# A change to a kernel

A Trainium2 kernel in raw Bass. Each change is traced through the code before it is run; then its result is given, and at the end why.

## The inputs

From the reference program:

~~~python
D_MODEL = 1024
BATCH = 1
SEQ = 1024
DEPTH = 1
DEC_BATCH = 8
DEC_SEQ = 4
PAST_LEN = 2048
PAGE_SIZE = 128
HEAD_DIM = 64
A_HEADS = 8
A_WIDTH = A_HEADS * HEAD_DIM
B_HEADS = 8
B_KV_HEADS = 2
B_GROUP = B_HEADS // B_KV_HEADS
B_WIDTH = B_HEADS * HEAD_DIM
B_KV_WIDTH = B_KV_HEADS * HEAD_DIM
MIX_WIDTH = A_WIDTH + B_WIDTH
DECAY_LORA = 64
ICLR_LORA = 64
GATE_LORA = 128
SHIFT_W = 3 * A_WIDTH + DECAY_LORA + ICLR_LORA + GATE_LORA
IN_W = SHIFT_W + B_WIDTH + 2 * B_KV_WIDTH
WINDOW = 128
ATTN_BLOCK = 128
N_GROUPS = 4
EXPERTS_PER_GROUP = 4
N_EXPERTS = N_GROUPS * EXPERTS_PER_GROUP
TOP_K_INNER = 2
EXPERT_FF = 512
MOE_BLOCK = 128
RMS_EPS = 1e-6
LNX_EPS = 64e-5
DECAY_OFFSET = 0.5
kernel_name = "hymba_rwkv7_swa_sink_hiermoe_step"
~~~

The reference program's inputs, by name, type and shape:

~~~text
x_prompt: float32 [1, 1024, 1024]
x_sample: float32 [8, 4, 1024]
state_rwkv: float32 [1, 8, 8, 64, 64]
state_shift: float32 [1, 8, 1792]
cache_win_k: float32 [1, 8, 128, 2, 64]
cache_win_v: float32 [1, 8, 128, 2, 64]
norm_mix_g: float32 [1, 1024]
w_in: float32 [1, 1024, 2560]
mu_shift: float32 [1, 1792]
w_decay0: float32 [1, 512]
w_decay_up: float32 [1, 64, 512]
w_iclr0: float32 [1, 512]
w_iclr_up: float32 [1, 64, 512]
w_gate_up: float32 [1, 128, 512]
k_k: float32 [1, 512]
k_a: float32 [1, 512]
r_k: float32 [1, 8, 64]
lnx_g: float32 [1, 512]
lnx_b: float32 [1, 512]
attn_sink: float32 [1, 8]
attn_norm_g: float32 [1, 512]
w_out: float32 [1, 1024, 1024]
norm_ffn_g: float32 [1, 1024]
w_route_group: float32 [1, 1024, 4]
b_route_group: float32 [1, 4]
w_route_expert: float32 [1, 1024, 16]
b_route_expert: float32 [1, 16]
w_exp_gate: float32 [1, 16, 1024, 512]
w_exp_up: float32 [1, 16, 1024, 512]
w_exp_down: float32 [1, 16, 512, 1024]
norm_final_g: float32 [1024]
~~~

## The kernel

This version passes the check below. Parts that the changes do not touch are left out, as marked.

~~~python
import numpy as np
import concourse.bass as bass
from concourse import mybir
from contextlib import ExitStack
F32 = mybir.dt.float32
I32 = mybir.dt.int32
U8 = mybir.dt.uint8
ALU = mybir.AluOpType
ACT = mybir.ActivationFunctionType
AX = mybir.AxisListType
P = 128
D = 1024
KB = D // P
SEQ = 1024
DB, DT = 8, 4
NS = DB * DT
TOK = SEQ + NS
HD = 64
# ... lines 19 to 21 left out
GRP = BH // BKV
# ... lines 23 to 26 left out
NE = NG * EPG
FF = 512
HP = AH // 2
NT = SEQ // P
W = 1 + SEQ + DB * (DT + 1)
W1 = W - 1
G3 = [(0, 355), (355, 355), (710, 355)]
# ... lines 34 to 40 stand in the diff
NC = SEQ // CH
NB_ = 2
JB = NT // NB_
DECAY = float(np.exp(-0.5))
# ... lines 45 to 48 left out
ORDER = [KK_, VV_, 0, 1, 2, 3, LORA] + [f(hp) for hp in range(HP) for f in (K_, V_, R_)] + [GD]
THIRDS = [(0, 0), (1, 0), (0, 1), (1, 1), (0, 2), (1, 2)] + [(n, g) for n in range(2, 20) for g in range(3)]
ARENA = 20 * W + KB * W + HP * W1 + 15504
# ... lines 52 to 54 left out
kvs_ok cache_in bias_in level_in level_ok sc_ps sc_ok m_ok e_ok p_norm pt_ps pt_ok ob_ps ob_ok gam_ok gamma_ok
rt_ps rt_act rt_dve r_eye rl_ps rl_ok rc_ps rc_ok rg_ps rg_ok ru_ps ru_ok rx_ps rx_ok rxt_ps rxt_ok rm_ps rm_ok
rra_ps re_ok rs_ps rs_ok ryl_ps ryl_ok rsc_ps rsb_ok ryy_ps ry_ok sf_ps sf_ok
sa_pe sa_act sa_dve r_dve r_act r_pe
# ... lines 59 to 66 stand in the diff
    head_ones = (i[:, None] // HD == i[None, :] // HD) * 1.0
    strict = (i[:, None] < i[None, :]) * 1.0
    r, k = i % CH, np.arange(CH)
    m64 = np.concatenate([r[:, None] < k[None, :], r[:, None] <= k[None, :]], axis=1) * 1.0
    eye64 = np.tile(np.eye(HD), (2, 1))
    ones = np.ones((P, P))
# ... lines 73 to 79 stand in the diff
        low = (k[:, None] // (2 * m) == k[None, :] // (2 * m)) & (k[:, None] % (2 * m) >= m) & (k[None, :] % (2 * m) < m)
        levels += [np.tile(low, (2, 1)), np.tile(low.T, (2, 1))]
    level = np.concatenate(levels, axis=1).astype(np.float32)
    slopes = 2.0 ** (-8.0 * np.arange(1, BH + 1) / BH)
    j = np.arange(2 * P)
# ... lines 85 to 88 left out
    j = np.arange(WIN)
    dist = t[:, None] + WIN - j[None, :]
    old = np.where(dist < WIN, dist, -1)
    jb, jt = np.arange(NS) // DT, np.arange(NS) % DT
    new = np.where((b[:, None] == jb) & (jt[None, :] <= t[:, None]), t[:, None] - jt[None, :], -1)
    dist = np.concatenate([old, new], axis=1)
# ... lines 95 to 102 stand in the diff
    ctx = ExitStack()
    with ctx:
        def sem(name):
            return ctx.enter_context(nc.semaphore(name))
        def sb(name, shape, dt=F32):
            return ctx.enter_context(nc.sbuf_tensor(name, shape, dt))
        table = sb("table", [P, sum(TABLE_W.values())])
        at, T = 0, {}
# ... lines 111 to 113 left out
        ident = T["ident"]
# ... lines 115 to 121 left out
        stat = sb("stat", [P, 64])
# ... lines 123 to 129 left out
        def part(at, n):
            assert at + n <= ARENA, (at, n)
            return arena[:, at:at + n]
# ... lines 133 to 208 left out
        NTT = NT + 1
        MX = pT[:, 0:8, 1:1 + TOK]
        X20 = 8 * W
        X2 = part(X20, NTT * D).rearrange("p (t d) -> p t d", t=NTT)
# ... lines 213 to 218 left out
        h2 = part(VM0, 2 * D).rearrange("p (s d) -> p s d", s=2)
        sqj2 = part(F0 + 8192 + D, D)
        h2T = part(VM0 + 2 * D, 2 * D).rearrange("p (s b t) -> p s b t", s=2, b=KB)
        gffn = part(F0 + 8192, D)
        wr20 = part(F0 + 8192 + 2 * D, KB * 20).rearrange("p (b n) -> p b n", b=KB)
        rbias = part(F0 + 8192 + 2 * D + 160, 20)
# ... lines 225 to 232 stand in the diff
        R0 += 2 * CAP
# ... lines 234 to 249 stand in the diff
        eup = [ew[:, n * 12288 + 4096:n * 12288 + 8192].rearrange("p (b f) -> p b f", b=KB) for n in range(2)]
        edown = [ew[:, n * 12288 + 8192:(n + 1) * 12288].rearrange("p (b d) -> p b d", b=FF // P) for n in range(2)]
        XB = CAP - P
        xgA = part(0, 2 * D).rearrange("p (s d) -> p s d", s=2)
        xgB = part(2 * D, 2 * D).rearrange("p (s d) -> p s d", s=2)[0:XB]
        xgT = part(4 * D, 2 * KB * CAP).rearrange("p (s b c) -> p s b c", s=2, b=KB)
        eact = part(4 * D + 2 * KB * CAP, 2 * 4 * CAP).rearrange("p (s f c) -> p s f c", s=2, f=4)
        assert 4 * D + 2 * KB * CAP + 10 * CAP <= X20
        egl = part(4 * D + 2 * KB * CAP + 8 * CAP, 2 * CAP).rearrange("p (s c) -> p s c", s=2)
        Y0 = E0 + 24576
        eyA = part(Y0, 2 * D).rearrange("p (s d) -> p s d", s=2)
        assert Y0 + 2 * D <= F0 + 8192 + 2 * D + 180
# ... lines 262 to 269 stand in the diff
        s = {n: sem(n) for n in SEMS.split()}
        block = ctx.enter_context(nc.Block())
        def last_third(n):
            return n + 4 if n < 2 else 3 * n + 2
        def w_total(n):
# ... lines 275 to 280 stand in the diff
            if i < NT:
                return ap[:, :, 1 + i * P:1 + (i + 1) * P]
            return ap[:, :, 1 + SEQ:W].rearrange("p b (q t) -> p b q t", t=DT + 1)[:, :, :, 1:]
        def row(h):
            return slice(h % 2 * HD, (h % 2 + 1) * HD)
# ... lines 286 to 301 left out
        def alone(eng):
            eng.nop().then_inc(s["passed"], 1)
        @block.sync
        def _(sp):
            sp.dma_start(table[:, :], i["c_table"]).then_inc(s["consts"], 16)
            def load_x(t):
                if t >= 4:
                    sp.wait_ge(s["hT_ps"], 2 * (t - 3))
                src = i["x_prompt"][0, t * P:(t + 1) * P, :] if t < NT else i["x_sample"].rearrange("b t d -> (b t) d")
                sp.dma_start(xt[0:toks(t), t % 4, :], src).then_inc(s[f"x{t % 4}"], 16)
# ... lines 312 to 314 left out
            for n, k in zip(VECS, VEC_ROWS):
                dst = vecs_rows[at:at + k, :]
                src = i[n]
                if n == "r_k":
                    src = src[0].rearrange("(a b) d -> a (b d)", b=2)
                elif n == "attn_norm_g":
                    src = src[0].rearrange("(kv g d) -> g kv d", kv=2, g=GRP)
                    dst = dst.rearrange("g (kv d) -> g kv d", kv=2)
                else:
                    src = src[0].rearrange("(a b) -> a b", b=P)
                sp.dma_start(dst, src).then_inc(s["vecs_in"], 16)
                at += k
            def load_w(n):
                if n >= 3:
                    sp.wait_ge(s["p_ps"], last_third(n - 3) + 1)
                pos = ORDER[n]
                dst = wr[:, n % 3]
                src = i["w_in"][0].rearrange("(b p) c -> p b c", p=P)
                if Q_ <= pos < Q_ + GRP:
                    for kv in range(BKV):
                        c = SHIFT_W + HD * (kv * GRP + pos - Q_)
                        sp.dma_start(dst[:, :, kv * HD:(kv + 1) * HD], src[:, :, c:c + HD]).then_inc(s[f"w{n % 3}"], 16)
                else:
                    c = SRC_BLOCK[pos] * P
                    sp.dma_start(dst, src[:, :, c:c + P]).then_inc(s[f"w{n % 3}"], 16)
# ... lines 340 to 351 left out
            for dst, src in ((kc, "cache_win_k"), (vc, "cache_win_v")):
                sp.dma_start(dst, i[src][0].rearrange("b k v d -> k b (v d)")).then_inc(s["cache_in"], 16)
# ... lines 354 to 356 left out
            sp.dma_start(sinkb, i["attn_sink"].to_broadcast([P, BH])).then_inc(s["bias_in"], 16)
            for kv in range(BKV):
                sp.dma_start(sinks[:, kv:kv + 1], sink[kv * GRP:(kv + 1) * GRP][:, None, None].to_broadcast([GRP, NS, 1])).then_inc(s["bias_in"], 16)
# ... lines 360 to 363 left out
            sp.dma_start(o["cache_win_v_prompt"][0, 0].rearrange("t v d -> t (v d)"), vtok[:, NT - 1, :]).then_inc(s["win_out"], 16)
            for n, (dst, src) in enumerate((("cache_win_k_sample", "cache_win_k"), ("cache_win_v_sample", "cache_win_v"))):
                flat = lambda ap: ap[0].rearrange("b t v d -> b t (v d)")
                sp.dma_start(flat(o[dst])[:, 0:WIN - DT, :], flat(i[src])[:, DT:, :]).then_inc(s["win_out"], 16)
                sp.dma_start(flat(o[dst])[:, WIN - DT:, :], kvnew[:, n * P:(n + 1) * P]).then_inc(s["win_out"], 16)
# ... lines 369 to 414 left out
            sp.dma_start(X2[:, 0:NT, :], i["x_prompt"][0].rearrange("(t p) d -> p t d", p=P)).then_inc(s["x2_in"], 16)
            sp.dma_start(X2[0:NS, NT, :], i["x_sample"].rearrange("b t d -> (b t) d")).then_inc(s["x2_in"], 16)
            sp.dma_start(gffn, i["norm_ffn_g"].to_broadcast([P, D])).then_inc(s["g_in"], 16)
            sp.dma_start(gfin, i["norm_final_g"][None, :].to_broadcast([P, D])).then_inc(s["g_in"], 16)
            sp.dma_start(wr20[:, :, 0:NG], i["w_route_group"][0].rearrange("(b p) n -> p b n", p=P)).then_inc(s["g_in"], 16)
            sp.dma_start(wr20[:, :, NG:NG + NE], i["w_route_expert"][0].rearrange("(b p) n -> p b n", p=P)).then_inc(s["g_in"], 16)
            sp.dma_start(rbias[:, 0:NG], i["b_route_group"].to_broadcast([P, NG])).then_inc(s["g_in"], 16)
            sp.dma_start(rbias[:, NG:NG + NE], i["b_route_expert"].to_broadcast([P, NE])).then_inc(s["g_in"], 16)
# ... lines 423 to 436 stand in the diff
            rounds = sp.value_load(nround[0:1, 0:1], min_val=1, max_val=ROUNDS)
            with sp.Fori(0, ROUNDS) as r:
                with sp.If(rounds > r):
# ... lines 440 to 442 left out
                    with sp.Fori(1, NE // 2) as q:
                        for a in range(2):
                            sp.wait_ge(s["ya_ps"], 3 * (NE * r + 2 * q + a) - 3)
# ... lines 446 to 457 stand in the diff
        G512 = [(0, 512), (512, 512), (1024, NS)]
        def y_of(hp, n):
            return YT[hp][:, n * 512:(n + 1) * 512] if n < 2 else yS[:, hp, :]
# ... lines 461 to 466 left out
        def _(pe):
# ... lines 468 to 470 left out
            pe.transpose(ps[:, 7, 0:nv], vecs_rows[:, :], ident[0:nv, 0:nv]).then_inc(s["vec_ps"], 1)
# ... lines 472 to 503 left out
            def lora(hp):
                c = slice(hp * P, (hp + 1) * P)
                if hp == 0:
# ... lines 507 to 510 left out
                    pe.wait_ge(s["ob_ok"], NT)
# ... lines 512 to 705 left out
            def product(b, bank, lhs, rhs):
                for h in range(2 * JB):
                    for e in range(2):
                        last = pe.matmul(ps[row(e), 4 * b + bank, h * CH:(h + 1) * CH], lhs(e, h), rhs(e, h), start=True, stop=True)
                return last
# ... lines 711 to 898 left out
            pe.matmul(ps[:, 7, NTT * NE:2 * NTT * NE], T["ones"], rt_["OHs"], start=True, stop=True).then_inc(s["r_pe"], 1)
            def turn(g, a, first):
                pe.wait_ge(s[f"xg{a}"], 16 * g + (32 - 16 * a))
                for j in range(2):
                    if not first:
                        pe.wait_ge(s["xa_ok"], 2 * g + (j - 1))
                    for k in range(4):
                        last = pe.transpose(ps[:, j, k * P:(k + 1) * P], xgA[:, a, (4 * j + k) * P:(4 * j + k + 1) * P], ident)
                    last.then_inc(s["xa_ps"], 1)
                if not first:
                    pe.wait_ge(s["xb_ok"], g)
# ... lines 910 to 912 left out
                last.then_inc(s["xb_ps"], 1)
            def gate_up(g, a, first):
                pe.wait_ge(s["xa_ok"], 2 * g + 2)
                pe.wait_ge(s["xb_ok"], g + 1)
                pe.wait_ge(s[f"w{a}"], WBASE[a] + 24 * g + (48 - 24 * a))
                for f in range(4):
                    if not (first and f < 2):
                        pe.wait_ge(s["ac_ok"], 4 * g + (f - 1))
# ... lines 921 to 924 left out
                    last.then_inc(s["gu_ps"], 1)
            def down(g, a, first):
                pe.wait_ge(s["ac_ok"], 4 * g + 4)
                for n in range(2):
                    if not first:
                        if n == 0:
                            pe.wait_ge(s["yo_act"], g)
                        else:
                            pe.wait_ge(s["yo_dve"], 2 * g)
                    for k in range(4):
                        last = pe.matmul(ps[:, 5 + n, :], eact[:, a, k, 0:P], edown[a][:, k, n * 512:(n + 1) * 512], start=(k == 0), stop=(k == 3))
                    last.then_inc(s["ya_ps"], 1)
                for k in range(4):
                    for j in range(TQ):
                        last = pe.matmul(ps[j * XB:(j + 1) * XB, 7, 0:TD], eact[:, a, k, P:CAP], edown[a][:, k, j * TD:(j + 1) * TD],
                                         start=(k == 0), stop=(k == 3), tile_position=(0, j * XB))
                last.then_inc(s["ya_ps"], 1)
            pe.wait_ge(s["n_rounds"], 1)
            rounds = pe.value_load(nround[0:1, 0:1], min_val=1, max_val=ROUNDS)
            with pe.Fori(0, ROUNDS) as r:
# ... lines 945 to 953 stand in the diff
                    gate_up(g0, 0, True)
                    turn(g0 + 1, 1, False)
                    down(g0, 0, True)
                    gate_up(g0 + 1, 1, False)
                    with pe.Fori(1, NE // 2) as q:
# ... lines 959 to 966 left out
                    pe.wait_ge(s["round_done"], r + 1)
                    alone(pe)
        @block.scalar
        def _(act):
            def norm(t):
                n = toks(t)
                act.wait_ge(s[f"x{t % 4}"], 16 * (t // 4 + 1))
                act.activation(sqj[0:n, :], xt[0:n, t % 4, :], ACT.Square, accum_out=stat[0:n, t:t + 1]).then_inc(s["sumsq"], 1)
                act.wait_ge(s["ms_ok"], t + 1)
                act.activation(stat[0:n, 20 + t:21 + t], stat[0:n, 10 + t:11 + t], ACT.Sqrt).then_inc(s["std_ok"], 1)
            def evict(q):
                n, g = THIRDS[q]
                a, m = G3[g]
                pos = ORDER[n]
# ... lines 981 to 984 left out
                act.copy(pT[:, pos, a:a + m], ps[:, q % 2, 0:m]).then_inc(s["p_ok"], 1)
                if n >= 6 and g == 2:
                    act.wait_ge(s["p_ok"], q + 1)
                    c = SRC_BLOCK[pos]
                    act.copy(pT[:, pos, 1 + SEQ:W:DT + 1], shT[:, c * DB:(c + 1) * DB]).then_inc(s["prev_ok"], 1)
# ... lines 990 to 1002 left out
            def square(hp):
                act.wait_ge(s["mixed"], 2 + 3 * hp)
                act.activation(tD, pT[:, K_(hp), 1:W], ACT.Square, scale=V["k_k"][:, hp:hp + 1]).then_inc(s["kk_sq"], 1)
            def exps(hp):
# ... lines 1007 to 1010 left out
                act.activation(PINV[hp], tE[:, 0:SEQ], ACT.Exp, scale=DECAY).then_inc(s["exps"], 1)
                act.activation(tA[:, 0:SEQ], tA[:, 0:SEQ], ACT.Exp, scale=-DECAY).then_inc(s["exps"], 1)
                act.activation(tE[:, 0:SEQ], tE[:, 0:SEQ], ACT.Exp, scale=-DECAY).then_inc(s["exps"], 1)
                act.activation(raw_sample(tA), raw_sample(tA), ACT.Exp, scale=-DECAY).then_inc(s["exps"], 1)
            def root(hp):
# ... lines 1016 to 1018 left out
                act.activation(tD, tD, ACT.Exp, scale=-0.5).then_inc(s["kk_std"], 1)
# ... lines 1020 to 1122 left out
            for hp in range(HP):
# ... lines 1124 to 1138 left out
                for b in range(NB_):
                    m = 2 * hp + b
                    act.wait_ge(s["rg_ps"], m + 1)
                    act.copy(ZG[:, b, :, :, HD:], ps[:, 4 * b + 3, :].rearrange("p (u j c) -> p u j c", u=2, j=JB)).then_inc(s["rg_ok"], 1)
                for lv in range(1, LV):
                    for b in range(NB_):
                        act.wait_ge(s["ru_ps"], nth(hp, b, lv, LV - 1))
                        act.copy(U[:, b].rearrange("p h t -> p (h t)"), ps[:, 4 * b, :]).then_inc(s["ru_ok"], 1)
                for b in range(NB_):
                    m = 2 * hp + b
                    for u in range(2):
                        act.wait_ge(s["rm_ps"], 2 * m + u + 1)
                        act.copy(M[:, b, u].rearrange("p j c -> p (j c)"), ps[:, 4 * b + u, :]).then_inc(s["rm_ok"], 1)
                for b in range(NB_):
                    m = 2 * hp + b
                    act.wait_ge(s["ryl_ps"], m + 1)
                    act.copy(by_chunk(YT[hp], b), ps[:, 4 * b + 2:4 * b + 4, 0:JB * CH].rearrange("p e (j t) -> p e j t", j=JB)).then_inc(s["ryl_ok"], 1)
            act.wait_ge(s["sf_ps"], 1)
            act.copy(Sout, ps[0:HD, 6, :]).then_inc(s["sf_ok"], 1)
# ... lines 1158 to 1162 left out
            act.copy(shout2, ps[0:1 + DB, 7, 0:2 * P]).then_inc(s["ptail_ok"], 1)
# ... lines 1164 to 1169 left out
            act.activation(gms[:, 0:TOK], gms[:, 0:TOK], ACT.Exp, scale=-0.5).then_inc(s["f_std"], 1)
            act.wait_ge(s["ys_ps"], 1)
            act.copy(yS[:, :, :], ps[:, 6, 0:HP * NS].rearrange("p (h t) -> p h t", h=HP)).then_inc(s["ys_ok"], 1)
            for hp in range(HP):
# ... lines 1174 to 1177 left out
                act.activation(gsq[:, SEQ:TOK], yS[:, hp, :], ACT.Square).then_inc(s["f_sq"], 1)
# ... lines 1179 to 1187 left out
                act.activation(grs[:, 0:TOK], grs[:, 0:TOK], ACT.Exp, scale=-0.5).then_inc(s["f_std"], 1)
            for t in range(NTT):
# ... lines 1190 to 1193 left out
                act.activation(sqj2[0:n, :], X2[0:n, t, :], ACT.Square, accum_out=stat[0:n, t:t + 1]).then_inc(s["sumsq"], 1)
                act.wait_ge(s["sumsq"], NTT + t + 1)
                act.activation(stat[0:n, 10 + t:11 + t], stat[0:n, t:t + 1], ACT.Sqrt, scale=1.0 / D, bias=eps[0:n, 0:1]).then_inc(s["std_ok"], 1)
                for j in range(2):
# ... lines 1198 to 1200 left out
                    act.copy(h2T[:, t % 2, 4 * j:4 * j + 4, 0:n], ps[:, 4 + j, 0:4 * n].rearrange("p (k c) -> p k c", k=4)).then_inc(s["hT_ok"], 1)
            act.wait_ge(s["r_dve"], 1)
            act.activation(rt_["gb"], rt_["ga"], ACT.Exp).then_inc(s["r_act"], 1)
            act.wait_ge(s["r_dve"], 2)
            act.activation(rt_["m2"], rt_["m2"], ACT.Exp).then_inc(s["r_act"], 1)
            def turned(g, a):
                for j in range(2):
                    act.wait_ge(s["xa_ps"], 2 * g + (j + 1))
                    act.copy(xgT[:, a, 4 * j:4 * j + 4, 0:P], ps[:, j, :].rearrange("p (k c) -> p k c", k=4)).then_inc(s["xa_ok"], 1)
            def silu(g, a, first):
                for f in range(4):
                    act.wait_ge(s["gu_ps"], 4 * g + (f + 1))
# ... lines 1213 to 1259 stand in the diff
        @block.vector
        def _(dve):
            chain = [0]
            def link(ins):
                chain[0] += 1
                ins.then_inc(s["dve"], 1)
                dve.wait_ge(s["dve"], chain[0])
            def mix(pos, tmp):
                c = SRC_BLOCK[pos]
                block = pT[:, pos, 1:W]
                dve.tensor_copy(tails[:, c, :], pT[:, pos, SEQ:W:DT + 1]).then_inc(s["tails_ok"], 1)
                link(dve.tensor_tensor(tmp, pT[:, pos, 0:W1], block, ALU.subtract))
                return dve.scalar_tensor_tensor(block, tmp, V["mu_shift"][:, c:c + 1], block, ALU.mult, ALU.add)
            def x_scale(t):
                n = toks(t)
                dve.wait_ge(s["sumsq"], t + 1)
                dve.tensor_scalar(stat[0:n, 10 + t:11 + t], stat[0:n, t:t + 1], 1.0 / D, RMS_EPS, ALU.mult, ALU.add).then_inc(s["ms_ok"], 1)
                dve.wait_ge(s["std_ok"], t + 1)
                link(dve.reciprocal(stat[0:n, 30 + t:31 + t], stat[0:n, 20 + t:21 + t]))
                dve.tensor_scalar(xt[0:n, t % 4, :], xt[0:n, t % 4, :], stat[0:n, 30 + t:31 + t], None, ALU.mult).then_inc(s["h_ok"], 1)
            def x_turned(t):
# ... lines 1281 to 1283 left out
                for j in range(2):
                    dve.wait_ge(s["hT_ps"], 2 * t + j + 1)
                    g = V["norm_mix_g"][:, 4 * j:4 * j + 4]
                    src = ps[:, 2 + 2 * (t % 2) + j, 0:4 * n].rearrange("p (k c) -> p k c", k=4)
                    dst = cols(hT[:, 4 * j:4 * j + 4, :], t)
                    if t < NT:
                        dve.tensor_tensor(dst, src, g[:, :, None].to_broadcast([P, 4, n]), ALU.mult).then_inc(s["hT_ok"], 1)
# ... lines 1291 to 1311 left out
                    last = dve.tensor_tensor_scan(tE[:, c * P:(c + 1) * P], T["ones"], tA[:, c * P:(c + 1) * P], 0.0, ALU.mult, ALU.add)
# ... lines 1313 to 1352 left out
            def a_masked(u):
# ... lines 1354 to 1359 left out
                src = ps[:, 2:4, :].rearrange("p b (g k) -> p (b g) k", g=2)
# ... lines 1361 to 1410 left out
            m64 = T["m64"][:, None, :].to_broadcast([P, JB, P])
# ... lines 1412 to 1417 left out
            def r_masked(hp, b):
# ... lines 1419 to 1421 left out
                for u in range(2):
                    src = ps[:, 4 * b + u, :].rearrange("p (j c) -> p j c", j=JB)
# ... lines 1424 to 1443 left out
            def r_reads(hp):
# ... lines 1445 to 1447 left out
                for e in range(2):
                    src = ps[:, 3 + 4 * e, :].rearrange("p (j t) -> p j t", j=NT)
                    last = dve.tensor_tensor(y[:, e, 1 - e:], y[:, e, 1 - e:], src[:, 1 - e:], ALU.add)
                last.then_inc(s["ry_ok"], 1)
            def r_outer(hp, b):
                m = 2 * hp + b
                dve.wait_ge(s["rra_ps"], m + 1)
                src = ps[:, 4 * b + 2:4 * b + 4, :].rearrange("p e (a j t) -> p a e j t", a=2, j=JB)
                r = by_chunk(r_of(hp), b)
                dve.tensor_tensor(r, src[:, 0], r, ALU.add).then_inc(s["re_ok"], 1)
                dve.tensor_tensor(by_chunk(z_of(hp), b), src[:, 1], T["eye64"][:, None, None, :].to_broadcast([P, 2, JB, HD]), ALU.add).then_inc(s["re_ok"], 1)
            def r_states(hp, b):
# ... lines 1460 to 1462 left out
                dve.tensor_tensor(by_chunk(NBT[hp], b), ps[:, 4 * b:4 * b + 2, 0:JB * CH].rearrange("p e (j t) -> p e j t", j=JB),
                                  g[:, :, :, None].to_broadcast([P, 2, JB, HD]), ALU.mult).then_inc(s["rs_ok"], 1)
# ... lines 1465 to 1497 left out
            dve.memset(eps[:, 1:2], LNX_EPS).then_inc(s["eps_ok"], 1)
            dve.wait_ge(s["f_std"], 1)
            for g in range(GRP):
                dve.scalar_tensor_tensor(MX[:, g, 0:SEQ], MX[:, g, 0:SEQ], V["attn_norm_g"][:, g:g + 1], gms[:, 0:SEQ], ALU.mult, ALU.mult)\
                   .then_inc(s["f_mx"], 1)
                dve.scalar_tensor_tensor(MX[:, g, SEQ:TOK], qs[:, g * NS:(g + 1) * NS], V["attn_norm_g"][:, g:g + 1],
                                         gms[:, SEQ:TOK], ALU.mult, ALU.mult).then_inc(s["f_mx"], 1)
            for hp in range(HP):
                dve.wait_ge(s["f_mean"], hp + 1)
                dve.tensor_tensor(YT[hp], YT[hp], ps[:, 0:2, :].rearrange("p b c -> p (b c)"), ALU.subtract)
                dve.tensor_tensor(yS[:, hp, :], yS[:, hp, :], ps[:, 2, 0:NS], ALU.subtract).then_inc(s["f_yc"], 1)
# ... lines 1509 to 1511 left out
                dst, dsts = MX[:, 4 + hp, 0:SEQ], MX[:, 4 + hp, SEQ:TOK]
# ... lines 1513 to 1517 left out
                dve.tensor_tensor(dst, dst, ps[:, 6:8, :].rearrange("p b c -> p (b c)"), ALU.mult).then_inc(s["f_mx"], 1)
                dve.tensor_tensor(dsts, dsts, ps[:, 5, NS:2 * NS], ALU.mult).then_inc(s["f_mx"], 1)
            dve.wait_ge(s["x2_in"], 32)
            for t in range(NTT):
                n = toks(t)
                dve.wait_ge(s["g_ps"], t + 1)
                dve.tensor_tensor(X2[0:n, t, :], X2[0:n, t, :], ps[0:n, 2 * (t % 2):2 * (t % 2) + 2, :].rearrange("p b c -> p (b c)"), ALU.add)\
                   .then_inc(s["g_x2"], 1)
                dve.wait_ge(s["g_x2"], t + 1)
                dve.wait_ge(s["std_ok"], NTT + t + 1)
                if t == 0:
# ... lines 1529 to 1535 stand in the diff
            by = lambda n, k: X[n].rearrange("p (t k) -> p t k", k=k)
            wide = lambda ap, k: ap[:, :, None].to_broadcast([P, NTT, k])
            lg = by("lg", 20)
            first4 = T["iota"][:, 0:4][:, None, :].to_broadcast([P, NTT, 4])
            def first_max(src, top, out, tmp):
                link(dve.tensor_tensor(tmp, src, wide(top, 4), ALU.is_equal))
                link(dve.scalar_tensor_tensor(out, first4, -4.0, tmp, ALU.add, ALU.mult))
                link(dve.tensor_reduce(X["den"], out, AX.X, ALU.min))
                link(dve.tensor_tensor(out, out, wide(X["den"], 4), ALU.is_equal))
# ... lines 1545 to 1549 left out
            dve.tensor_tensor(by("ga", 4), lg[:, :, 0:NG], wide(X["m"], 4), ALU.subtract).then_inc(s["r_dve"], 1)
# ... lines 1551 to 1556 left out
            link(dve.tensor_reduce(X["m1"], leg, AX.X, ALU.max))
            first_max(leg, X["m1"], oh1, oh2)
            link(dve.scalar_tensor_tensor(leg, oh1, -1e30, leg, ALU.mult, ALU.add))
            link(dve.tensor_reduce(X["m2"], leg, AX.X, ALU.max))
            dve.wait_ge(s["r_act"], 1)
            first_max(leg, X["m2"], oh2, by("ga", 4))
            dve.tensor_tensor(X["m2"], X["m2"], X["m1"], ALU.subtract).then_inc(s["r_dve"], 1)
            link(dve.tensor_reduce(X["gw"], by("gb", 4), AX.X, ALU.add))
            for name, oh in (("OH1", oh1), ("OH2", oh2)):
                O = X[name].rearrange("p (t g j) -> p t g j", t=NTT, g=NG)
                link(dve.tensor_tensor(O, by("ohg", 4)[:, :, :, None].to_broadcast([P, NTT, NG, EPG]),
                                       oh[:, :, None, :].to_broadcast([P, NTT, NG, EPG]), ALU.mult))
                link(dve.tensor_tensor(by(name, NE), by(name, NE), wide(T["valid"], NE), ALU.mult))
            dve.tensor_tensor(X["OHs"], X["OH1"], X["OH2"], ALU.add).then_inc(s["r_dve"], 1)
            dve.wait_ge(s["r_act"], 2)
            link(dve.tensor_scalar(X["den"], X["m2"], 1.0, None, ALU.add))
# ... lines 1573 to 1578 stand in the diff
            rank, tot = by("rank", NE), by("tot", NE)
            link(dve.memset(X["cnt"], 0.0))
            for t in range(NTT):
                link(dve.tensor_tensor(rank[:, t, :], rank[:, t, :], X["cnt"], ALU.add))
                link(dve.tensor_tensor(X["cnt"], X["cnt"], tot[:, t, :], ALU.add))
            for k, name in enumerate(("OH1", "OH2")):
# ... lines 1585 to 1595 stand in the diff
                link(dve.tensor_tensor(X["nr"], X["nr"], X["cmp"], ALU.add))
            dve.tensor_copy(nround[:, :], X["nr"]).then_inc(s["n_rounds"], 1)
            def turned(g, a):
                dve.wait_ge(s["xb_ps"], g + 1)
                dve.tensor_copy(xgT[:, a, :, P:CAP], ps[:, 2, 0:KB * XB].rearrange("p (k c) -> p k c", k=KB)).then_inc(s["xb_ok"], 1)
            def product(g, a):
# ... lines 1602 to 1614 stand in the diff
                with dve.If(rounds > r):
                    steps = [0]
                    def again(ins):
                        steps[0] += 1
                        ins.then_inc(s["dve_r"], 1)
                        dve.wait_ge(s["dve_r"], STEPS * r + steps[0])
                    for m in range(2 * NTT):
                        if m >= 2:
                            dve.wait_ge(s["hot_ps"], 2 * NTT * r + m - 1)
                        dve.tensor_scalar(hot[:, m % 2, :], T["iota"], X["rk"][:, m:m + 1], None, ALU.is_equal).then_inc(s["hot"], 1)
# ... lines 1625 to 1667 stand in the diff
        def _(pool):
            pool.memset(hT[:, :, 0:1], 0.0)
            pool.memset(hT[:, :, 1 + SEQ:W:DT + 1], 0.0).then_inc(s["pad_zero"], 1)
            pool.wait_ge(s["level_in"], 16)
# ... lines 1672 to 1679 left out
            def link(ins):
                chain[0] += 1
                ins.then_inc(s["pool"], 1)
                pool.wait_ge(s["pool"], chain[0])
# ... lines 1684 to 1692 left out
            for t in range(DT):
# ... lines 1694 to 1699 left out
                for vh in range(2):
                    q = slice(vh * HD, (vh + 1) * HD)
                    v = svv[q, t, 5, vh * (HD // 2):(vh + 1) * (HD // 2)]
                    last = pool.tensor_tensor(stm[q], svv[q, t, 2, :][:, None, :].to_broadcast([HD, HD // 2, HD]), v[:, :, None].to_broadcast([HD, HD // 2, HD]), ALU.mult)
                link(last)
                link(pool.tensor_tensor(sst, sst, stm, ALU.add))
# ... lines 1706 to 1715 stand in the diff
                with pool.If(rounds > r):
                    pool.wait_ge(s["i_ok"], r + 1)
                    for e in range(NE):
                        if e >= 2:
                            pool.wait_ge(s["xb_ps"], NE * r + (e - 1))
# ... lines 1721 to 1735 stand in the diff
    import concourse.bacc as bacc
    from concourse.bass_utils import run_bass_kernel_spmd
    nc = bacc.Bacc("TRN2", target_bir_lowering=False, num_devices=1)
    arrays, ins, outs = {}, {}, {}
    for name, a in {**inputs, **constants()}.items():
        a = np.ascontiguousarray(a)
        arrays[f"in_{name}"] = a
        ins[name] = nc.dram_tensor(f"in_{name}", a.shape, mybir.dt.from_np(a.dtype), kind="ExternalInput").ap()
# ... lines 1744 to 1755 left out
~~~

## The check

Each version is built for the chip and then run in the instruction-level simulator with its race detector on. The run must end, and the outputs must be finite and agree with the reference within bounds. A version can fail by a data race, a semaphore race, a deadlock, NaN or inf, wrong values, a read of memory that it has not written, or a refusal by the build. The simulator fills memory that was never written with NaN and refuses most reads of bytes that still belong to an earlier tile. The race detector takes semaphore waits and drains, with what follows from them, as order. Queue order serves between TensorE's matmuls and transposes, except in the row-tile case below; on another engine it does not order a compute instruction's write after an earlier compute instruction's read, whatever the distance. It also counts as data races, when nothing orders them, two engines on one PSUM bank and 32-partition quadrant, reads included; two matmuls from different row tiles of one tiling mode into one bank and quadrant; and two Pool instructions in which different Q7 cores both read or both write the same 16 partitions, the cores being counted from each operand's start partition. A wait on an engine's compute instruction covers its earlier compute instructions. Most reads of SBUF or PSUM bytes last written under another tensor's name are refused, padding included.

## Change 1, to the kernel above

~~~diff
--- before.py
+++ after.py
@@ -34,7 +34,6 @@
 G3B = [(0, 355), (355, 355), (710, 354)]
 NTT = NT + 1
 CAP = 160
-SLOTS = NE * CAP
 ROUNDS = -(-TOK // CAP)
 LV = 6
 CH = 64
@@ -59,8 +58,8 @@
 sv_out sv_in st_in pool sr_ok sy_out sy_in st_out ys_ps ys_ok
 eps_ok f_mean f_yc f_sq f_var f_ln f_std f_gate f_mx wo_in x2_in g_in g_ps g_x2 g_lg
 h2o0 h2o1 hot hot_ps i_ok n_rounds
-xa_ps xa_ok xb_ps xb_ok gu_ps sl_ok ac_ok ya_ps yo_act yo_dve yst0 yst1 round_done rows_done passed pos_ok dve_r xg0 xg1
-c0 c1 fin """
+xa_ps xa_ok xb_ps xb_ok gu_ps sl_ok ac_ok ya_ps yo_act yo_dve yst0 yst1 round_done passed s_ok dve_r xg0 xg1
+xl0 xl1 xl2 xl3 fin """
 def constants():
     i = np.arange(P)
     ident = np.eye(P)
@@ -73,7 +72,7 @@
     iota = np.tile(np.arange(CAP), (P, 1))
     tile_ = np.arange(NT + 1)
     tokid = i[:, None] + P * tile_[None, :]
-    table = np.concatenate([ident, head_ones, head_ones / HD, strict, m64, eye64, ones, iota, tokid, tokid < TOK], axis=1)
+    table = np.concatenate([ident, head_ones, head_ones / HD, strict, m64, eye64, ones, iota, tokid, tokid < TOK, -(TOK + i[:, None]), -4 * (TOK + P + i[:, None] % 32), i[:, None] // 32], axis=1)
     levels = []
     for lv in range(LV):
         m = 1 << lv
@@ -95,8 +94,8 @@
     sbias = np.stack([np.where(dist >= 0, -slopes[kv * GRP + g][:, None] * dist, -1e30) for kv in range(BKV)], axis=1)
     return {"c_table": table.astype(np.float32), "c_level": level, "c_bias": bias.astype(np.float32),
             "c_sbias": sbias.astype(np.float32)}
-TABLE = ["ident", "head_ones", "head_mean", "strict", "m64", "eye64", "ones", "iota", "tokid", "valid"]
-TABLE_W = dict(ident=P, head_ones=P, head_mean=P, strict=P, m64=P, eye64=HD, ones=P, iota=CAP, tokid=NT + 1, valid=NT + 1)
+TABLE = ["ident", "head_ones", "head_mean", "strict", "m64", "eye64", "ones", "iota", "tokid", "valid", "spareA", "spareB", "quarter"]
+TABLE_W = dict(ident=P, head_ones=P, head_mean=P, strict=P, m64=P, eye64=HD, ones=P, iota=CAP, tokid=NT + 1, valid=NT + 1, spareA=1, spareB=1, quarter=1)
 VECS = ["norm_mix_g", "mu_shift", "w_decay0", "w_iclr0", "k_k", "k_a", "r_k", "lnx_g", "lnx_b", "attn_norm_g"]
 VEC_ROWS = [8, 14, 4, 4, 4, 4, 4, 4, 4, 4]
 def program(nc, i, o):
@@ -225,8 +224,8 @@
         R0 = F0 + 8192 + 2 * D + 180
         rt_ = {}
         for n, k in (("lg", 180), ("ga", 36), ("gb", 36), ("ohg", 36), ("prod", 144), ("leg", 36), ("oh1", 36), ("oh2", 36), ("OH1", 144), ("OH2", 144),
-                     ("OHs", 144), ("tot", 144), ("rank", 144), ("cnt", 16), ("ei", 18), ("rk", 18), ("ov", 18), ("pos", 18), ("m", 9), ("gw", 9), ("m1", 9), ("m2", 9),
-                     ("den", 9), ("mc", 1), ("nr", 1), ("cmp", 1), ("OHT", 288)):
+                     ("OHs", 144), ("tot", 144), ("rank", 144), ("cnt", 16), ("rk", 18), ("m", 9), ("gw", 9), ("m1", 9), ("m2", 9),
+                     ("den", 9), ("mc", 1), ("nr", 1), ("cmp", 1), ("t16", 16), ("u16", 16)):
             rt_[n] = part(R0, k)
             R0 += k
         hot = part(R0, 2 * CAP).rearrange("p (s r) -> p s r", s=2)
@@ -234,16 +233,16 @@
         gfin = part(R0, D)
         R0 += D
         assert R0 + 2 * D <= ARENA, R0
-        posi = sb("posi", [P, 2, NTT], I32)
         idxA = sb("idxA", [P, NE], I32)
         idxB = sb("idxB", [P, NE], I32)
         nround = sb("nround", [P, 1], I32)
         wts2 = sb("wts2", [P, 2, NTT])
-        wtr = sb("wtr", [P, 2, NTT])
-        STEPS = 4 + 2 * NTT
+        rowA = sb("rowA", [P, NE], I32)
+        rowB = sb("rowB", [P, NE], I32)
+        STEPS = 7
         eps = sb("eps", [P, 2])
         h2_dram = nc.dram_tensor("h2_dram", [TOK, D], F32).ap()
-        y_dram = nc.dram_tensor("y_dram", [SLOTS, D], F32).ap()
+        x_dram = nc.dram_tensor("x_dram", [TOK + CAP, D], F32).ap()
         E0 = X20 + NTT * D
         ew = part(E0, 2 * 3 * 4096)
         egate = [ew[:, n * 12288:n * 12288 + 4096].rearrange("p (b f) -> p b f", b=KB) for n in range(2)]
@@ -262,8 +261,14 @@
         TQ = P // XB
         TD = D // TQ
         eyB = part(R0, 2 * TD).rearrange("p (s d) -> p s d", s=2)
-        cy = part(E0, NTT * 2 * D).rearrange("p (t k d) -> p t k d", t=NTT, k=2)
-        y_slots = y_dram.rearrange("(e c) d -> e c d", c=CAP)
+        R0 += 2 * TD
+        OHX = part(R0, 2 * NTT * 3 * NE).rearrange("p (m a e) -> p m a e", m=2 * NTT, a=3)
+        R0 += 2 * NTT * 3 * NE
+        wA = part(R0, NE)
+        wB = part(R0 + NE, NE)
+        assert R0 + 2 * NE <= ARENA
+        yo = part(E0, NTT * D).rearrange("p (t d) -> p t d", t=NTT)
+        x_quarters = x_dram.rearrange("r (j c) -> (r j) c", j=TQ)
         ps = ctx.enter_context(nc.psum_tensor("ps", [P, 8, 512], F32))
         def smp_src(hp):
             return [tD, tC, pT[:, K_(hp), 1:W], tA, pT[:, R_(hp), 1:W], v_of(hp)]
@@ -275,6 +280,7 @@
             return sum(32 if Q_ <= ORDER[v] < Q_ + GRP else 16 for v in range(n % 3, n + 1, 3))
         UNIT_AT = {38 + 4 * k // 3: k for k in range(NU + 4)}
         LORA_AT, KK_AT, BONUS_AT = ([2 * q + 1 for q in at] for at in ((31, 37, 43, 50), (33, 39, 45, 52), (36, 42, 49, 58)))
+        XL = [(0, 1), (1, 3), (3, 6), (6, NT)]
         def toks(i):
             return P if i < NT else NS
         def cols(ap, i):
@@ -423,14 +429,15 @@
             for t in range(NTT):
                 sp.wait_ge(s["h_ok"], NTT + t + 1)
                 sp.dma_start(h2_dram[t * P:t * P + toks(t), :], h2[0:toks(t), t % 2, :]).then_inc(s[f"h2o{t % 2}"], 16)
+                sp.dma_start(x_dram[t * P:t * P + toks(t), :], X2[0:toks(t), t, :]).then_inc(s[f"h2o{t % 2}"], 16)
             def load_expert(e, a):
                 for dst, name in ((egate, "w_exp_gate"), (eup, "w_exp_up"), (edown, "w_exp_down")):
                     sp.dma_start(dst[a], i[name][0, e].rearrange("(b p) f -> p b f", p=P)).then_inc(s[f"w{a}"], 16)
             sp.wait_ge(s["g_lg"], NTT)
             sp.wait_ge(s["hT_ps"], 4 * NTT)
             sp.wait_ge(s["h_ok"], 2 * NTT)
-            sp.wait_ge(s["h2o0"], 16 * 5)
-            sp.wait_ge(s["h2o1"], 16 * 4)
+            sp.wait_ge(s["h2o0"], 32 * 5)
+            sp.wait_ge(s["h2o1"], 32 * 4)
             for a in range(2):
                 load_expert(a, a)
             sp.wait_ge(s["n_rounds"], 1)
@@ -446,12 +453,16 @@
                             load_expert(2 * q + a, a)
                     sp.wait_ge(s["round_done"], r + 1)
                     alone(sp)
+            x_rows = x_dram[0:SEQ].rearrange("(t p) d -> p t d", p=P)
+            for n, (a, b) in enumerate(XL):
+                sp.dma_start(X2[:, a:b, :], x_rows[:, a:b]).then_inc(s[f"xl{n}"], 16)
+            sp.dma_start(X2[0:NS, NT, :], x_dram[SEQ:TOK]).then_inc(s["xl3"], 16)
             for t in range(NTT):
                 sp.wait_ge(s["fin"], t + 1)
                 dst = o["y_prompt"][0, t * P:(t + 1) * P, :] if t < NT else o["y_sample"].rearrange("b t d -> (b t) d")
-                sp.dma_start(dst, cy[0:toks(t), t, 0, :]).then_inc(s[f"h2o{t % 2}"], 16)
-            sp.wait_ge(s["h2o0"], 2 * 16 * 5)
-            sp.wait_ge(s["h2o1"], 2 * 16 * 4)
+                sp.dma_start(dst, yo[0:toks(t), t, :]).then_inc(s[f"h2o{t % 2}"], 16)
+            sp.wait_ge(s["h2o0"], 48 * 5)
+            sp.wait_ge(s["h2o1"], 48 * 4)
             sp.wait_ge(s["win_out"], 16 * 6)
             sp.wait_ge(s["sh_out"], 32)
             sp.wait_ge(s["st_out"], 32)
@@ -945,9 +956,12 @@
                 with pe.If(rounds > r):
                     for m in range(2 * NTT):
                         pe.wait_ge(s["hot"], 2 * NTT * r + m + 1)
-                        rhs = rt_["OHT"][:, m * NE:(m + 1) * NE]
-                        pe.matmul(ps[:, 7, 0:NE], hot[:, m % 2, 0:P], rhs, start=(m == 0), stop=(m == 2 * NTT - 1))
-                        pe.matmul(ps[0:XB, 6, 0:NE], hot[:, m % 2, P:CAP], rhs, start=(m == 0), stop=(m == 2 * NTT - 1)).then_inc(s["hot_ps"], 1)
+                        rhs = OHX[:, m].rearrange("p a e -> p (a e)")
+                        pe.matmul(ps[:, 7, 0:3 * NE], hot[:, m % 2, 0:P], rhs, start=(m == 0), stop=(m == 2 * NTT - 1))
+                        for j in range(TQ):
+                            last = pe.matmul(ps[j * XB:(j + 1) * XB, 6, 0:3 * NE], hot[:, m % 2, P:CAP], rhs,
+                                             start=(m == 0), stop=(m == 2 * NTT - 1), tile_position=(0, j * XB))
+                        last.then_inc(s["hot_ps"], 1)
                     pe.wait_ge(s["i_ok"], r + 1)
                     g0 = NE * r
                     turn(g0, 0, True)
@@ -1213,47 +1227,31 @@
                     if not (first and f < 2):
                         act.wait_ge(s["ac_ok"], 4 * g + (f - 1))
                     act.activation(egl[:, f % 2, :], ps[:, 3 + f % 2, 0:CAP], ACT.Silu).then_inc(s["sl_ok"], 1)
-            def rows_out(g, a, early):
-                if not early:
-                    act.wait_ge(s[f"yst{a}"], 16 * g)
+            def rows_out(r, e):
+                g = NE * r + e
+                if e >= 2:
+                    act.wait_ge(s[f"yst{e % 2}"], 16 * NE * r + 32 * (e // 2))
                 act.wait_ge(s["ya_ps"], 3 * g + 1)
-                act.copy(eyA[:, a, 0:512], ps[:, 5, :]).then_inc(s["yo_act"], 1)
-            def store(g, e, a):
-                act.wait_ge(s["yo_act"], g + 1)
-                act.wait_ge(s["yo_dve"], 2 * g + 2)
-                act.dma_start(y_slots[e, 0:P, :], eyA[:, a, :]).then_inc(s[f"yst{a}"], 16)
-                act.dma_start(y_slots[e, P:CAP, :].rearrange("r (j c) -> j r c", j=TQ), eyB[:, a, :]).then_inc(s[f"yst{a}"], 16)
-            act.nop().then_inc(s["yst1"], 16)
+                act.activation(eyA[:, e % 2, 0:512], ps[:, 5, :], ACT.Copy, scale=wA[:, e:e + 1]).then_inc(s["yo_act"], 1)
             act.wait_ge(s["n_rounds"], 1)
             rounds = act.value_load(nround[0:1, 0:1], min_val=1, max_val=ROUNDS)
             with act.Fori(0, ROUNDS) as r:
                 with act.If(rounds > r):
                     g0 = NE * r
-                    turned(g0, 0)
-                    silu(g0, 0, True)
-                    turned(g0 + 1, 1)
-                    rows_out(g0, 0, True)
-                    silu(g0 + 1, 1, False)
-                    store(g0, 0, 0)
-                    with act.Fori(1, NE // 2) as q:
-                        g = NE * r + 2 * q
-                        turned(g, 0)
-                        rows_out(g - 1, 1, False)
-                        silu(g, 0, False)
-                        store(g - 1, 2 * q - 1, 1)
-                        turned(g + 1, 1)
-                        rows_out(g, 0, False)
-                        silu(g + 1, 1, False)
-                        store(g, 2 * q, 0)
-                    rows_out(g0 + (NE - 1), 1, False)
-                    store(g0 + (NE - 1), NE - 1, 1)
-                    act.wait_ge(s["yst0"], 16 * NE * (r + 1))
-                    act.wait_ge(s["yst1"], 16 * NE * (r + 1) + 16)
-                    act.nop().then_inc(s["rows_done"], 1)
+                    for e in range(NE):
+                        turned(g0 + e, e % 2)
+                        if e:
+                            rows_out(r, e - 1)
+                        silu(g0 + e, e % 2, e == 0)
+                    rows_out(r, NE - 1)
                     act.wait_ge(s["round_done"], r + 1)
                     alone(act)
+            act.activation(stat[:, 40:41], eps[:, 0:1], ACT.Sqrt)
             for t in range(NTT):
                 n = toks(t)
+                for k, (a, b) in enumerate(XL):
+                    if t == a:
+                        act.wait_ge(s[f"xl{k}"], 16 + 16 * (k == 3))
                 act.activation(sqj2[0:n, :], X2[0:n, t, :], ACT.Square, accum_out=stat[0:n, t:t + 1]).then_inc(s["sumsq"], 1)
                 act.wait_ge(s["sumsq"], 2 * NTT + t + 1)
                 act.activation(stat[0:n, 10 + t:11 + t], stat[0:n, t:t + 1], ACT.Sqrt, scale=1.0 / D, bias=eps[0:n, 0:1]).then_inc(s["std_ok"], 1)
@@ -1529,7 +1527,7 @@
                     dve.wait_ge(s["g_in"], 16 * 6)
                 if t >= 2:
                     dve.wait_ge(s["hT_ps"], 2 * NTT + 2 * (t - 1))
-                    dve.wait_ge(s[f"h2o{t % 2}"], 16 * (t // 2))
+                    dve.wait_ge(s[f"h2o{t % 2}"], 32 * (t // 2))
                 link(dve.reciprocal(stat[0:n, 20 + t:21 + t], stat[0:n, 10 + t:11 + t]))
                 dve.scalar_tensor_tensor(h2[0:n, t % 2, :], X2[0:n, t, :], stat[0:n, 20 + t:21 + t], gffn[0:n, :], ALU.mult, ALU.mult).then_inc(s["h_ok"], 1)
             X = rt_
@@ -1573,6 +1571,11 @@
             link(dve.tensor_tensor(X["den"], X["den"], X["gw"], ALU.mult))
             link(dve.reciprocal(wts2[:, 0, :], X["den"]))
             link(dve.tensor_tensor(wts2[:, 1, :], wts2[:, 0, :], X["m2"], ALU.mult))
+            for k, name in enumerate(("OH1", "OH2")):
+                ks = slice(k * NTT, (k + 1) * NTT)
+                dve.tensor_tensor(OHX[:, ks, 0], by(name, NE), wide(T["tokid"], NE), ALU.mult)
+                dve.tensor_copy(OHX[:, ks, 1], by(name, NE))
+                link(dve.tensor_tensor(OHX[:, ks, 2], by(name, NE), wide(wts2[:, k, :], NE), ALU.mult))
             dve.wait_ge(s["r_pe"], 1)
             link(dve.tensor_copy(X["rank"], ps[:, 7, 0:NTT * NE]))
             link(dve.tensor_copy(X["tot"], ps[:, 7, NTT * NE:2 * NTT * NE]))
@@ -1585,11 +1588,7 @@
                 ks = slice(k * NTT, (k + 1) * NTT)
                 link(dve.tensor_tensor(by("prod", NE), by(name, NE), rank, ALU.mult))
                 link(dve.tensor_reduce(X["rk"][:, ks], by("prod", NE), AX.X, ALU.add))
-                link(dve.tensor_tensor(by("prod", NE), by(name, NE), T["iota"][:, 0:NE][:, None, :].to_broadcast([P, NTT, NE]), ALU.mult))
-                link(dve.tensor_reduce(X["ei"][:, ks], by("prod", NE), AX.X, ALU.add))
-                link(dve.tensor_tensor(X["OHT"][:, k * NTT * NE:(k + 1) * NTT * NE].rearrange("p (t e) -> p t e", e=NE), by(name, NE), wide(T["tokid"], NE), ALU.mult))
             link(dve.tensor_reduce(X["mc"], X["cnt"], AX.X, ALU.max))
-            link(dve.tensor_scalar(X["ei"], X["ei"], float(CAP), None, ALU.mult))
             link(dve.memset(X["nr"], 1.0))
             for j in range(1, ROUNDS):
                 link(dve.tensor_scalar(X["cmp"], X["mc"], float(CAP * j), None, ALU.is_gt))
@@ -1602,13 +1601,14 @@
                 for f in range(4):
                     dve.wait_ge(s["sl_ok"], 4 * g + (f + 1))
                     dve.tensor_tensor(eact[:, a, f, :], egl[:, f % 2, :], ps[:, 3 + f % 2, CAP:2 * CAP], ALU.mult).then_inc(s["ac_ok"], 1)
-            def rows_out(g, a, early):
-                if not early:
-                    dve.wait_ge(s[f"yst{a}"], 16 * g)
+            def rows_out(r, e):
+                g = NE * r + e
+                if e >= 2:
+                    dve.wait_ge(s[f"yst{e % 2}"], 16 * NE * r + 32 * (e // 2))
                 dve.wait_ge(s["ya_ps"], 3 * g + 2)
-                dve.tensor_copy(eyA[:, a, 512:], ps[:, 6, :]).then_inc(s["yo_dve"], 1)
+                dve.tensor_scalar(eyA[:, e % 2, 512:], ps[:, 6, :], wA[:, e:e + 1], None, ALU.mult).then_inc(s["yo_dve"], 1)
                 dve.wait_ge(s["ya_ps"], 3 * g + 3)
-                dve.tensor_copy(eyB[:, a, :], ps[:, 7, 0:TD]).then_inc(s["yo_dve"], 1)
+                dve.tensor_scalar(eyB[:, e % 2, :], ps[:, 7, 0:TD], wB[:, e:e + 1], None, ALU.mult).then_inc(s["yo_dve"], 1)
             dve.wait_ge(s["n_rounds"], 1)
             rounds = dve.value_load(nround[0:1, 0:1], min_val=1, max_val=ROUNDS)
             with dve.Fori(0, ROUNDS) as r:
@@ -1625,43 +1625,33 @@
                     dve.wait_ge(s["hot_ps"], 2 * NTT * r + 2 * NTT)
                     dve.tensor_copy(idxA[:, :], ps[:, 7, 0:NE])
                     dve.tensor_copy(idxB[0:XB, :], ps[0:XB, 6, 0:NE]).then_inc(s["i_ok"], 1)
-                    again(dve.tensor_scalar(X["ov"], X["rk"], float(CAP), None, ALU.is_lt))
-                    again(dve.scalar_tensor_tensor(X["ov"], X["rk"], 0.0, X["ov"], ALU.is_ge, ALU.mult))
-                    again(dve.tensor_tensor(X["pos"], X["ei"], X["rk"], ALU.add))
-                    again(dve.tensor_tensor(X["pos"], X["pos"], X["ov"], ALU.mult))
-                    dve.tensor_copy(posi.rearrange("p k t -> p (k t)"), X["pos"]).then_inc(s["pos_ok"], 1)
-                    dve.tensor_tensor(wtr.rearrange("p k t -> p (k t)"), wts2.rearrange("p k t -> p (k t)"), X["ov"], ALU.mult)
+                    dve.tensor_copy(wA, ps[:, 7, 2 * NE:3 * NE])
+                    dve.tensor_copy(wB, ps[:, 6, 2 * NE:3 * NE])
+                    again(dve.tensor_scalar(X["t16"], ps[:, 7, NE:2 * NE], -1.0, T["spareA"], ALU.add, ALU.mult))
+                    again(dve.tensor_tensor(X["t16"], ps[:, 7, 0:NE], X["t16"], ALU.add))
+                    dve.tensor_copy(rowA[:, :], X["t16"])
+                    again(dve.tensor_scalar(X["u16"], ps[:, 6, NE:2 * NE], -1.0, T["spareB"], ALU.add, ALU.mult))
+                    again(dve.scalar_tensor_tensor(X["u16"], ps[:, 6, 0:NE], float(TQ), X["u16"], ALU.mult, ALU.add))
+                    again(dve.tensor_scalar(X["u16"], X["u16"], T["quarter"], None, ALU.add))
+                    again(dve.tensor_copy(rowB[:, :], X["u16"]))
+                    dve.nop().then_inc(s["s_ok"], 1)
                     dve.wait_ge(s["hot"], 2 * NTT * r + 2 * NTT)
-                    dve.tensor_scalar(X["rk"], X["rk"], float(-CAP), None, ALU.add)
+                    again(dve.tensor_scalar(X["rk"], X["rk"], float(-CAP), None, ALU.add))
                     g0 = NE * r
-                    turned(g0, 0)
-                    product(g0, 0)
-                    turned(g0 + 1, 1)
-                    rows_out(g0, 0, True)
-                    product(g0 + 1, 1)
-                    with dve.Fori(1, NE // 2) as q:
-                        g = NE * r + 2 * q
-                        turned(g, 0)
-                        rows_out(g - 1, 1, False)
-                        product(g, 0)
-                        turned(g + 1, 1)
-                        rows_out(g, 0, False)
-                        product(g + 1, 1)
-                    rows_out(g0 + (NE - 1), 1, False)
-                    for t in range(NTT):
-                        n = toks(t)
-                        dve.wait_ge(s[f"c{t % 2}"], 32 * (NTT // 2 + 1 - t % 2) * r + 32 * (t // 2 + 1))
-                        again(dve.scalar_tensor_tensor(X2[0:n, t, :], cy[0:n, t, 0, :], wtr[0:n, 0, t:t + 1], X2[0:n, t, :], ALU.mult, ALU.add))
-                        again(dve.scalar_tensor_tensor(X2[0:n, t, :], cy[0:n, t, 1, :], wtr[0:n, 1, t:t + 1], X2[0:n, t, :], ALU.mult, ALU.add))
+                    for e in range(NE):
+                        turned(g0 + e, e % 2)
+                        if e:
+                            rows_out(r, e - 1)
+                        product(g0 + e, e % 2)
+                    rows_out(r, NE - 1)
                     assert steps[0] == STEPS
-                    dve.nop().then_inc(s["round_done"], 1)
                     dve.wait_ge(s["round_done"], r + 1)
                     alone(dve)
             def final(t):
                 n = toks(t)
                 dve.wait_ge(s["std_ok"], 2 * NTT + t + 1)
                 link(dve.reciprocal(stat[0:n, 20 + t:21 + t], stat[0:n, 10 + t:11 + t]))
-                dve.scalar_tensor_tensor(cy[0:n, t, 0, :], X2[0:n, t, :], stat[0:n, 20 + t:21 + t], gfin[0:n, :], ALU.mult, ALU.mult).then_inc(s["fin"], 1)
+                dve.scalar_tensor_tensor(yo[0:n, t, :], X2[0:n, t, :], stat[0:n, 20 + t:21 + t], gfin[0:n, :], ALU.mult, ALU.mult).then_inc(s["fin"], 1)
             for t in range(NTT):
                 final(t)
         @block.gpsimd
@@ -1706,10 +1696,20 @@
                 link(pool.tensor_tensor(stm, sst, row(4), ALU.mult))
                 sum_keys(sy[:, t, :, None])
             pool.nop().then_inc(s["sr_ok"], 1)
+            def scatter(r, e):
+                g = NE * r + e
+                pool.wait_ge(s["yo_act"], g + 1)
+                pool.wait_ge(s["yo_dve"], 2 * g + 2)
+                if e:
+                    pool.wait_ge(s[f"yst{1 - e % 2}"], 16 * NE * r + 32 * ((e + 1) // 2))
+                alone(pool)
+                for dst, src, rows in ((x_dram, eyA, rowA), (x_quarters, eyB, rowB)):
+                    pool.indirect_dma_start(dst, bass.IndirectOffsetOnAxis(rows[:, e:e + 1], 0), src[:, e % 2, :], None,
+                                            compute_op=ALU.add).then_inc(s[f"yst{e % 2}"], 16)
             def gather(dst, src, idx):
                 return pool.indirect_dma_start(dst, None, src, bass.IndirectOffsetOnAxis(idx, 0))
-            pool.wait_ge(s["h2o0"], 16 * 5)
-            pool.wait_ge(s["h2o1"], 16 * 4)
+            pool.wait_ge(s["h2o0"], 32 * 5)
+            pool.wait_ge(s["h2o1"], 32 * 4)
             pool.wait_ge(s["n_rounds"], 1)
             rounds = pool.value_load(nround[0:1, 0:1], min_val=1, max_val=ROUNDS)
             with pool.Fori(0, ROUNDS) as r:
@@ -1721,15 +1721,15 @@
                         alone(pool)
                         gather(xgA[:, e % 2, :], h2_dram, idxA[:, e:e + 1]).then_inc(s[f"xg{e % 2}"], 16)
                         gather(xgB[:, e % 2, :], h2_dram, idxB[0:XB, e:e + 1]).then_inc(s[f"xg{e % 2}"], 16)
-                    pool.wait_ge(s["pos_ok"], r + 1)
-                    pool.wait_ge(s["rows_done"], r + 1)
-                    for t in range(NTT):
-                        n = toks(t)
-                        if t >= 2:
-                            pool.wait_ge(s[f"c{t % 2}"], 32 * (NTT // 2 + 1 - t % 2) * r + 32 * (t // 2))
-                        alone(pool)
-                        for k in range(2):
-                            gather(cy[0:n, t, k, :], y_dram, posi[0:n, k, t:t + 1]).then_inc(s[f"c{t % 2}"], 16)
+                        if e == 2:
+                            pool.wait_ge(s["s_ok"], r + 1)
+                        if e >= 3:
+                            scatter(r, e - 3)
+                    for e in range(NE - 3, NE):
+                        scatter(r, e)
+                    pool.wait_ge(s["yst0"], 16 * NE * (r + 1))
+                    pool.wait_ge(s["yst1"], 16 * NE * (r + 1))
+                    pool.nop().then_inc(s["round_done"], 1)
                     pool.wait_ge(s["round_done"], r + 1)
                     alone(pool)
 def kernel(**inputs):
~~~

### Trace

1. Hunks in order.
- `SLOTS` goes. Semaphores `rows_done pos_ok c0 c1` go, and `s_ok xl0..xl3` come.
- The table gains `spareA`, `spareB`, `quarter`, one column each.
- The arena loses `ei ov pos OHT` and gains `t16 u16`, `OHX`, `wA`, `wB`, `yo`. `posi`, `wtr` give way to `rowA`, `rowB`. `STEPS` is 7. `y_dram` gives way to `x_dram [TOK + CAP, D]`.
- SP also stores X2 to `x_dram`, uses new h2o totals, and reloads X2 after the rounds.
- PE: hot matmuls have 48 columns in bank 7 and in four column tiles of bank 6.
- ACT and DVE: expert loops are unrolled, rows are scaled by the weights, and ACT's stores are gone.
- DVE: builds OHX, `wA/wB` and `rowA/rowB`; the combining loop is gone.
- Pool: accumulating scatters into `x_dram`, then `round_done`.

2. Space. W=1065, W1=1064, so ARENA = 29820+4256+15504 = 49580. The old names sum to 1684; with hot 320 and gfin 1024 that is 3028, and the passing `R0 + 2*D <= ARENA` bounds the base at 49580-2048-3028 = 44504. The new sum is 1374+320+1024+512 (eyB)+864 (OHX)+32 = 4126, so the end is at most 48630, inside the arena. Outside it, posi and wtr give back 144 bytes per partition against 128 for rowA/rowB and 12 of table.

3. h2o counts. Each tile now gives 32. For t=4 DVE waits `32 * (t // 2)` = 64, meaning tiles 0 and 2. Tile 2's DMAs follow its h_ok, which followed h2o0>=32, so no later increment can fill an earlier count. Totals are 160 and 128; with outputs 240 = 48*5 and 192 = 48*4. Agreed.

4. OHX. Two unlinked writes and a linked one; the wait on the third covers the first two, and wts2 was linked before. PE reads OHX after `hot`, a later DVE increment. In rows 32..127 of tile 8, wts2 enters a product with a zero one-hot. Whether `lg` is filled there is in left-out lines, so nothing is concluded.

5. Hot matmuls. XB=32, TQ=4: outputs go to partitions 32j of bank 6 with `tile_position=(0, j * XB)`, all one row tile. Can `start` in one quadrant clear another? The Trainium skill's PSUM page limits the clear to the bank and the quadrants written, so no. Bank 7 gets 48 columns. DVE reads after hot_ps reaches 18 in round 0. The next writer of banks 6 and 7 is `down`, which waits ac_ok, a DVE increment after these reads. No conflict.

6. Index arithmetic. Used slot: count 1, so t16 = (1-1)*spareA + tok = tok. Empty: (0-1)*(-(1056+p)) = 1056+p, up to 1183. For B, used: 4*tok+j; empty: 4*(1184+p%32)+j, top 4863. `x_quarters` has 1216*4 = 4864 rows, so it is in range. Indices are unique within one DMA, and A and B of one expert touch different tokens and different spare rows. eyB's partition 32j+i holds column block j, which `quarter` = p//32 matches. `again` calls: two on t16, three on u16, rowB, rk, so seven. Immediate plus [P,1] scalars, and a single PSUM tensor input per instruction, are legal.

7. rowA, rowB, wA, wB order. `again(...rowB...)` waits for completion and covers the rowA copy; then the nop gives s_ok, which Pool awaits at e=2 before any scatter. ACT reads wA after ya_ps, which follows ac_ok and so the DVE copy. Rewriting in round 1 follows round_done, after both yst totals. Closed.

8. yst counts. Scatter e=1 waits yst0>=32; e=2 waits yst1>=32; e=3 waits yst0>=64; e=15 waits yst0>=256. Each is exactly the previous expert complete, so accumulates to one token from two experts are serialised, as the Trainium skill's DMA page demands. `rows_out` at e=2 waits yst0>=32 before refilling slot 0; at e=15, yst1 >= 224, seven odd experts. The round ends at 16*NE = 256 each. The dropped initial nop of 16 matches the dropped +16.

9. Deadlock? Pool at e=3 gathers 3 (needs turn 1), then scatters 0 (needs rows_out 0, after down 0). rows_out(e) needs scatter(e-2), behind gather(e+1), which needs turn(e-1); that comes before down(e-2). A middle trip e=8: scatter 6 behind gather 9, needing turn 7. No cycle. PE's loop body is left out, but its printed counts are unchanged. After gather 15, scatters 12 to 15 follow.

10. After the rounds. SP waits round_done, so all scatters have landed, then loads X2; X2's former DMA reads ended with h2o. Chunks: ACT waits xl0=16 at t=0, xl1 at 1, xl2 at 3, xl3=32 at 6, the sample rows included. DVE's `final` follows std_ok. yo overlays expert weights, whose PE reads precede round_done. If round 1 is skipped, round 0's wait stands.

11. Who writes x_dram before the accumulate reads it? The only plain writes are `x_dram[t * P:t * P + toks(t), :]`: rows 0..1023, then 1024..1055. Rows 1056..1215 exist for empty slots and have no writer in the diff. The name is new, so no left-out line can write it. The scatter has `compute_op=ALU.add`, and the DMA page says the accumulate reads its destination and writes it later.

12. Are empty slots certain? There are 1056*2 = 2112 assignments. One round offers 16*160 = 2560 slots, so at least 448 are empty; further rounds add more. Each empty slot carries zero weight and does NaN + 0 = NaN in a spare row. The final loads take `x_dram[0:SEQ]` and `x_dram[SEQ:TOK]`, so the NaN never reaches an output. It does arise in an executed instruction, from bytes never written.

13. Ranking. Space, counts, PSUM and order all close. What remains is the accumulate on rows 1056 and up, met at the first scatter whose expert has an empty slot, on every schedule. The check names NaN and an unwritten read as failures. Only a simulator that lets NaN pass in a scratch DMA would let it through, and that is not settled by the code. The forecast is NaN on the way, with real doubt because the outputs themselves stay clean.

Verdict before the run: it produces NaN or inf (chance of passing: 45 in 100).

### Result

The version passed the check. It also gave the right result on a Trainium2 chip.

## Why change 1 passed

A near version failed with a semaphore race:

~~~text
SemaphoreRace: Pool (I-10514) waits for semaphore $243 yst0 >= 16, which can be met by Pool (I-10491) (incremented it to 16) and also by Pool (I-10494) (incremented it to 32): on hardware the wait may pass after either.
~~~

From that version to this one (the hunks that bear on the fault; 4 others are left out):

~~~diff
--- before.py
+++ after.py
@@ -1228,10 +1228,10 @@
                         act.wait_ge(s["ac_ok"], 4 * g + (f - 1))
                     act.activation(egl[:, f % 2, :], ps[:, 3 + f % 2, 0:CAP], ACT.Silu).then_inc(s["sl_ok"], 1)
-            def rows_out(g, e, early):
-                if not early:
-                    act.wait_ge(s[f"yst{e % 2}"], 16 * g)
+            def rows_out(r, e):
+                g = NE * r + e
+                if e >= 2:
+                    act.wait_ge(s[f"yst{e % 2}"], 16 * NE * r + 32 * (e // 2))
                 act.wait_ge(s["ya_ps"], 3 * g + 1)
                 act.activation(eyA[:, e % 2, 0:512], ps[:, 5, :], ACT.Copy, scale=wA[:, e:e + 1]).then_inc(s["yo_act"], 1)
-            act.nop().then_inc(s["yst1"], 16)
             act.wait_ge(s["n_rounds"], 1)
             rounds = act.value_load(nround[0:1, 0:1], min_val=1, max_val=ROUNDS)
@@ -1696,8 +1697,10 @@
                 sum_keys(sy[:, t, :, None])
             pool.nop().then_inc(s["sr_ok"], 1)
-            def scatter(g, e):
+            def scatter(r, e):
+                g = NE * r + e
                 pool.wait_ge(s["yo_act"], g + 1)
                 pool.wait_ge(s["yo_dve"], 2 * g + 2)
-                pool.wait_ge(s[f"yst{1 - e % 2}"], 16 * g + 16 * (e % 2 == 0))
+                if e:
+                    pool.wait_ge(s[f"yst{1 - e % 2}"], 16 * NE * r + 32 * ((e + 1) // 2))
                 alone(pool)
                 for dst, src, rows in ((x_dram, eyA, rowA), (x_quarters, eyB, rowB)):
~~~

The easiest place to break is the order between experts' accumulating scatters, since one token goes to two experts. The DMA page says an accumulate reads its destination and writes it later, and another write landing in between is lost; it requires waiting for the earlier DMA's semaphore. Each `scatter` adds 16 twice to its parity's semaphore, so expert 0 is complete only at `yst0` = 32.

The near version waited for `16 * g + 16 * (e % 2 == 0)`. At e=1 that is 16, one of the two DMAs; at e=3 it is 48 where 64 is needed. For even experts the counts were right, because an extra `act.nop()` put 16 on `yst1`: e=2 waited for 48 = 16 + 32. The message names `yst0 >= 16` and Pool increments to 16 and to 32, which fit expert 0's two DMAs. The DMA page adds that two DMAs in flight can fill such a count together.

Now `32 * ((e + 1) // 2)` gives 32, 32, 64 for e = 1, 2, 3 and 256 for e = 15, always the previous expert's full total. In `rows_out`, `32 * (e // 2)` likewise covers both stores before a slot is refilled. Within one expert the A and B scatters share no row: tokens differ, and spare rows are 1056 to 1183 and 1184 to 1215.

The trace in hindsight. The forecast was wrong. Steps 11 to 13 made a failure of rows 1056 and up of `x_dram`. That no printed line writes them is true, but step 12 took "NaN + 0 = NaN" as a failing event without showing that the check looks there. The printed code pointed the other way: empty slots gather from `h2_dram` at index 0, not from a spare row of `x_dram`; the reload takes only `x_dram[0:SEQ]` and `x_dram[SEQ:TOK]`; and indices are unique within each DMA, so a spare row's content cannot enter a token's row. Step 13 itself noted that the outputs stay clean, and still chose NaN. Whether the simulator holds NaN in those rows, or ignores it in this accumulate, the pass does not tell. The passing version has the unwritten spare rows.

Step 8 recounts correctly and closes the real risk, e=15's 256 and 224 included. The sums of steps 2, 3 and 6 also hold.

To carry over. Where two accumulating DMAs per expert share a semaphore and rows can recur between experts, check that each wait equals the previous expert's full total, for both parities. For scratch rows that only absorb empty slots, follow whether any later read takes them before calling their content a failure.
